# Retiming of the opening phase (weight loads, splits, first row units), of the early-gate buffer and of the first feed-forward units

A Trainium2 kernel in raw Bass, reviewed for correctness before it was run.

## The reference

~~~python
import math
import jax, jax.numpy as jnp
from jax import lax
import numpy as np
D_MODEL = 2048
BATCH = 1
SEQ = 256
DEPTH = 1
GLA_HEADS = 4
GLA_DK = D_MODEL // 2
GLA_DV = D_MODEL
GLA_HK = GLA_DK // GLA_HEADS
GLA_HV = GLA_DV // GLA_HEADS
GLA_RANK = 16
GLA_TAU = 16.0
GLA_CHUNK = 64
FOX_HEADS = 16
FOX_HD = D_MODEL // FOX_HEADS
FOX_BLOCK = 128
FOX_W = FOX_HEADS * FOX_HD
D_FF = 4 * D_MODEL
N_MOD = 6
EPS = 1e-6
IN_SIZES = (GLA_DK, GLA_DK, GLA_DV, GLA_DV, GLA_RANK,
            FOX_W, FOX_W, FOX_W, FOX_HEADS,
            D_MODEL, D_MODEL)
D_IN = 2 * GLA_DK + 2 * GLA_DV + GLA_RANK + 3 * FOX_W + FOX_HEADS + 2 * D_MODEL
kernel_name = "hybrid_gla_fox_adaln_block"
def _split_points():
    return [int(v) for v in np.cumsum(np.array(IN_SIZES))[:-1]]
def rms_norm(x, g):
    xf = x.astype(jnp.float32)
    y = xf * lax.rsqrt(jnp.mean(xf * xf, axis=-1, keepdims=True) + EPS)
    return (y * g.astype(jnp.float32)).astype(x.dtype)
def to_heads(t, n):
    b, s, _ = t.shape
    return t.reshape(b, s, n, -1).transpose(0, 2, 1, 3)
def merge_heads(t):
    b, h, s, d = t.shape
    return t.transpose(0, 2, 1, 3).reshape(b, s, h * d)
def gla_chunked(q, k, v, log_a):
    B, H, S, dk = q.shape
    dv = v.shape[-1]
    n_chunks = S // GLA_CHUNK
    def chunks(t):
        return t.astype(jnp.float32).reshape(B, H, n_chunks, GLA_CHUNK, t.shape[-1]).transpose(2, 0, 1, 3, 4)
    causal = jnp.tril(jnp.ones((GLA_CHUNK, GLA_CHUNK), dtype=bool))
    def step(state, inp):
        qc, kc, vc, lac = inp
        b = jnp.cumsum(lac, axis=-2)
        b_last = b[..., -1:, :]
        q_dec = qc * jnp.exp(b)
        attn = jnp.einsum('bhtd,bhsd->bhts', q_dec, kc * jnp.exp(-b))
        attn = jnp.where(causal, attn, 0.0)
        o = jnp.einsum('bhts,bhsv->bhtv', attn, vc) + jnp.einsum('bhtd,bhdv->bhtv', q_dec, state)
        k_dec = kc * jnp.exp(b_last - b)
        state = state * jnp.swapaxes(jnp.exp(b_last), -1, -2) + jnp.einsum('bhsd,bhsv->bhdv', k_dec, vc)
        return state, o
    state0 = jnp.zeros((B, H, dk, dv), jnp.float32)
    _, o = lax.scan(step, state0, (chunks(q), chunks(k), chunks(v), chunks(log_a)))
    return o.transpose(1, 2, 0, 3, 4).reshape(B, H, S, dv).astype(v.dtype)
def forgetting_attention(q, k, v, log_f):
    S = q.shape[2]
    scale = 1.0 / math.sqrt(q.shape[-1])
    cum = jnp.cumsum(log_f, axis=-1)
    outs = []
    for i in range(S // FOX_BLOCK):
        q0, end = i * FOX_BLOCK, (i + 1) * FOX_BLOCK
        qb = q[:, :, q0:end]
        kb, vb = k[:, :, :end], v[:, :, :end]
        s = jnp.einsum('bhtd,bhsd->bhts', qb, kb).astype(jnp.float32) * scale
        s = s + cum[:, :, q0:end, None] - cum[:, :, None, :end]
        qpos = jnp.arange(q0, end)[:, None]
        kpos = jnp.arange(end)[None, :]
        s = jnp.where(kpos <= qpos, s, -jnp.inf)
        p = jax.nn.softmax(s, axis=-1).astype(v.dtype)
        outs.append(jnp.einsum('bhts,bhsd->bhtd', p, vb))
    return jnp.concatenate(outs, axis=2)
def setup_inputs(seed: int = 0) -> dict:
    key = jax.random.key(seed)
    ks = jax.random.split(key, 20)
    f32 = jnp.float32
    nrm = lambda k, shape, s: jax.random.normal(k, shape, f32) * s
    D = D_MODEL
    return {
        "x": nrm(ks[0], (BATCH, SEQ, D), 1.0),
        "c": nrm(ks[1], (BATCH, D), 1.0),
        "w_ada": nrm(ks[2], (DEPTH, D, N_MOD * D), 0.5 * D ** -0.5),
        "b_ada": nrm(ks[3], (DEPTH, N_MOD * D), 0.01),
        "g_norm1": 1.0 + nrm(ks[4], (DEPTH, D), 0.05),
        "w_in": nrm(ks[5], (DEPTH, D, D_IN), D ** -0.5),
        "w_gla_a_up": nrm(ks[6], (DEPTH, GLA_RANK, GLA_DK), GLA_RANK ** -0.5),
        "b_gla_a": 1.0 + nrm(ks[7], (DEPTH, GLA_DK), 0.5),
        "g_gla_out": 1.0 + nrm(ks[8], (DEPTH, GLA_HV), 0.05),
        "b_fox_f": 2.0 + nrm(ks[9], (DEPTH, FOX_HEADS), 1.0),
        "w_proj_gla": nrm(ks[10], (DEPTH, GLA_DV, D), GLA_DV ** -0.5),
        "w_proj_fox": nrm(ks[11], (DEPTH, FOX_W, D), FOX_W ** -0.5),
        "w_out": nrm(ks[12], (DEPTH, D, D), D ** -0.5),
        "g_norm2": 1.0 + nrm(ks[13], (DEPTH, D), 0.05),
        "w_ff1": nrm(ks[14], (DEPTH, D, D_FF), D ** -0.5),
        "w_ff2": nrm(ks[15], (DEPTH, D_FF, D), D_FF ** -0.5),
        "g_final": 1.0 + nrm(ks[16], (D,), 0.05),
    }
def reference(x, c, w_ada, b_ada, g_norm1, w_in, w_gla_a_up, b_gla_a, g_gla_out, b_fox_f,
              w_proj_gla, w_proj_fox, w_out, g_norm2, w_ff1, w_ff2, g_final):
    cond = jax.nn.silu(c)
    split_pts = _split_points()
    for l in range(DEPTH):
        mod = (cond @ w_ada[l] + b_ada[l])[:, None, :]
        shift1, scale1, gate1, shift2, scale2, gate2 = jnp.split(mod, N_MOD, axis=-1)
        h = rms_norm(x, g_norm1[l]) * (1.0 + scale1) + shift1
        proj = h @ w_in[l]
        (gq, gk, gv, gg, ga_low, fq, fk, fv, f_logit, gate_a, gate_b) = jnp.split(proj, split_pts, axis=-1)
        log_a = jax.nn.log_sigmoid((ga_low @ w_gla_a_up[l] + b_gla_a[l]).astype(jnp.float32)) / GLA_TAU
        o_a = gla_chunked(to_heads(gq * (GLA_HK ** -0.5), GLA_HEADS), to_heads(gk, GLA_HEADS),
                          to_heads(gv, GLA_HEADS), to_heads(log_a, GLA_HEADS))
        o_a = merge_heads(rms_norm(o_a, g_gla_out[l])) * jax.nn.silu(gg)
        log_f = jax.nn.log_sigmoid((f_logit + b_fox_f[l]).astype(jnp.float32)).transpose(0, 2, 1)
        o_b = merge_heads(forgetting_attention(to_heads(fq, FOX_HEADS), to_heads(fk, FOX_HEADS),
                                               to_heads(fv, FOX_HEADS), log_f))
        merged = jax.nn.sigmoid(gate_a) * (o_a @ w_proj_gla[l]) + jax.nn.sigmoid(gate_b) * (o_b @ w_proj_fox[l])
        x = x + gate1 * (merged @ w_out[l])
        h2 = rms_norm(x, g_norm2[l]) * (1.0 + scale2) + shift2
        x = x + gate2 * (jnp.square(jax.nn.relu(h2 @ w_ff1[l])) @ w_ff2[l])
    return rms_norm(x, g_final)
_drawn_inputs = setup_inputs
def setup_inputs(seed=0):
    import zlib
    import numpy as np
    out = dict(_drawn_inputs(seed))
    spreads = {}
    factors = {'b_ada': 3.465, 'g_norm1': 4.654, 'g_gla_out': 8.0, 'g_norm2': 8.0}
    for name, (base, spread) in spreads.items():
        noise = np.random.default_rng([zlib.crc32(name.encode()), seed]).standard_normal(out[name].shape)
        drawn = base * np.exp(spread * noise) if base else spread * noise
        out[name] = __import__('jax').numpy.asarray(drawn.astype(out[name].dtype))
    for name, factor in factors.items():
        out[name] = (out[name] * factor).astype(out[name].dtype)
    return out
~~~

## The kernel before

This version passed the check below.

Parts that the change does not touch are left out, as marked.

~~~python
import concourse.bass as bass
from concourse import mybir
F32 = mybir.dt.float32
F32R = mybir.dt.float32r
ACT = mybir.ActivationFunctionType
ALU = mybir.AluOpType
AX_X = mybir.AxisListType.X
P = 128
D = 2048
S = 256
TT = S // P
KT = D // P
NB = 512
KU = 2
UG = KT // KU
LEAD = 3
RING = 5
WRING = 4
EPS = 1e-6
BIG = 3.4e38
HK, HV = 256, 512
CH = 64
NC = S // CH
RANK = 16
TAU = 16.0
FH, FD = 16, 128
FSC = FD ** -0.5
GSC = HK ** -0.5
C_GQ, C_GK, C_GV, C_GG, C_LOW = 0, 1024, 2048, 4096, 6144
C_FQ, C_FK, C_FV, C_FL, C_GA, C_GB = 6160, 8208, 10256, 12304, 12320, 14368
HEAD = [("gg", 0), ("gv", 0), ("fq", 0)]
EARLY = [("gb", 0)]
FOX = [("qk", 0), ("fk", 0), ("fv", 0)] + [(what, it) for it in range(1, 4) for what in ("fq", "fk", "fv")]
GLA = [(what, it) for it in range(1, 4) for what in ("qk", "gg", "gv")]
MIX = [(what, it) for it in range(4) for what in ("gb", "ob", "ga", "oa") if (what, it) not in EARLY]
OUT = [("out", n) for n in range(4)]
FF = [(what, 4 * it + n) for it in range(4) for what in ("up", "down") for n in range(4)]
NAME = HEAD + EARLY + FOX + GLA + MIX + OUT + FF
SEC = {name: s for s, name in enumerate(NAME)}
TURN = {name: n for n, name in enumerate(name for name in NAME if name[0] in ("fq", "fk", "qk", "up"))}
G_FOX = UG * len(HEAD + EARLY)
G_GLA = G_FOX + UG * len(FOX)
G_MIX = G_GLA + UG * len(GLA)
G_OUT = G_MIX + UG * len(MIX)
MIX_0 = G_MIX - UG * len(EARLY)
G_FF = G_OUT + UG * len(OUT)
NG = G_FF + UG * len(FF)
CHUNKS = (8, 8)
STARTS = [sum(CHUNKS[:_c]) for _c in range(len(CHUNKS))]
UNITS = [(name, (k0 + k) // KU) for k0, w in zip(STARTS, CHUNKS) for name in HEAD for k in range(0, w, KU)]
UNITS += [(name, u) for name in NAME[len(HEAD):] for u in range(UG)]
UNIT = {what: g for g, what in enumerate(UNITS)}
BANKS, USE = {}, {}
# ... lines 54 to 59 left out
FRING = 14
FIRST = 2 * len(CHUNKS)
PIECE = [(_n, _k) for _n in range(FIRST) for _k in range(KT)]
PIECES = len(PIECE)
P_LAST = [max(p for p in range(PIECES) if PIECE[p][0] == n) for n in range(FIRST)]
P_0 = [0] + [p + 1 for p in P_LAST]
def full(p):
    n, k = PIECE[p]
    return p > P_LAST[n] - 2 or (k % 4 != 1 if n else k in (0, 7))
def pieces_pe(p):
    return sum(not full(m) for m in range(p + 1))
def pe_group(n):
    own = [p for p in range(P_0[n], P_LAST[n] + 1) if not full(p)]
    return own[0], own[-1]
LOAD_AT = [15, 15, 15] + [17 + 7 * _i // 4 for _i in range(9)] + [32] + [33 + 4 * _i // 3 for _i in range(22)]
SHIFT_P = 55
FOX_EARLY = 2
LOADED, SPLIT, RUN = [0] * PIECES, [0] * PIECES, [0] * PIECES
for _g, _p in enumerate(LOAD_AT):
    for _r in range(_p, PIECES):
        LOADED[_r] = _g + 1
    for _r in range(max(_p + 2, KT), PIECES):
        SPLIT[_r] = _g + 1
    if _g < G_FOX + FOX_EARLY:
        for _r in range(max(LOAD_AT[_g | 1] + 3, KT + 1), PIECES):
            RUN[_r] = _g + 1
ADA0 = 2 * FIRST
RIDES = 8
ADA_COL = (3 * D, 3 * D + 2 * NB, 4 * D, 4 * D + 2 * NB, 2 * D, 2 * D + 2 * NB, 5 * D, 5 * D + 2 * NB)
GATE1 = 4
RIDE_AT = {}
MOD_AT = {}
SHIFTS = KT + UG
GB_SHIFTS = SHIFTS + UG
UP_SHIFTS = GB_SHIFTS + UG
SHIFT_Q = [G_FOX + n for n in (1, 3, 6, 8, 11, 13, 16, 18)]
SHIFT_GB = [G_GLA + 14 + 3 * n for n in range(UG)]
SHIFT_AT = {G_FOX + 22: 0, SHIFT_GB[-1] + 4: 3}
UP_FROM = MIX_0 + 34
def mods_before(m):
    return ADA0 + m + max(m - GATE1, 0)
def pieces_done(m, k):
    return 2 * (PIECES + m * KT + k + 1)
def sums_at(m, g):
    for h in range(1 if m < GATE1 else 2):
        MOD_AT[g + 2 * h] = (m, h)
    return g + (0 if m < GATE1 else 2)
def ride(m, g0, step, sums):
# ... lines 108 to 110 left out
def ride_all():
    for j, g in enumerate(SHIFT_Q):
        RIDE_AT[g] = ("w", j)
    for j, g in enumerate(SHIFT_GB):
        RIDE_AT[g] = ("w", SHIFTS + j)
    g, m, k, j, n, free = G_FOX + 4, 0, 0, UG, 0, 0
    while m < 6:
        if g in SHIFT_GB:
            g += 1
        if G_FOX + 24 <= g and j < SHIFTS and (n % 2 == 0 or g < free) or \
                UP_FROM <= g and GB_SHIFTS <= j < UP_SHIFTS and (n % 3 == 0 or g < free):
            RIDE_AT[g] = ("w", j)
            j += 1
# ... lines 124 to 137 left out
        n += 1
        g += 5 if g < G_FOX + 19 else 2 if g < G_GLA or g >= UP_FROM or n % 2 else 3
    assert j == UP_SHIFTS and not set(SHIFT_AT) & set(MOD_AT)
    return free
_g = max(ride_all(), G_OUT - 5)
_g = ride(6, _g, 2, G_FF + 13)
_g = ride(7, _g, 2, _g + 2 * KT)
def sums_before(g):
    return ADA0 + sum(a < g for a in MOD_AT), sum(a < g for a in SHIFT_AT)
LAST = ("down", 15)
G_LAST = NG - UG
# ... lines 149 to 155 left out
POS_G, POS_A, STREAM = {}, {}, []
# ... lines 157 to 163 left out
LANDED = []
# ... lines 165 to 167 left out
def build(nc, x, c, w_ada, b_ada, g_norm1, w_in, w_gla_a_up, b_gla_a, g_gla_out, b_fox_f,
# ... lines 169 to 192 left out
    slo = at("slo", [P, KT, CH], ro + 8192, F32R)
    r1 = region(KT * 2 * S * 4)
    oaT = at("oaT", [P, KT, 2, S], r1, F32R)
    x_in = at("x_in", [P, TT, D], r1)
    xT = at("xT", [P, KT, S], r1)
    ncrow = at("ncrow", [P, FH // 2, 3 * P], r1, F32R)
    xn = at("xn", [P, TT, D], r1 + 16384)
    rm = region(KT * S * 4)
    fq = at("fq", [P, 4, S], rm)
# ... lines 202 to 209 left out
    gt = region(15360)
    gq, gk, gv, gg = ([at(n + "0", shape, r1 + 16384 + o)] + [at(n, shape, gs + o)] * 3
                      for n, shape, o in (("gq", [P, 2, S], 0), ("gk", [P, 2, S], 2048),
                                          ("gv", [P, TT, NB], 4096), ("gg", [P, TT, NB], 8192)))
# ... lines 214 to 260 left out
    bi = new("bi", [33, NB])
    gout = at("gout", [P, HV], rm + 4096)
    modc = new("modc", [P, 4, KT])
    gcol = new("gcol", [P, 2, KT])
    cond = new("cond", [P, KT])
    vrow = at("vrow", [2 * KT, P], gs)
    ctmp = at("ctmp", [P, KT], gs + 512)
    ctm2 = at("ctm2", [P, KT], gs + 576)
    accv = at("accv", [P, 2, NB], gs)
    accq = at("accq", [P, NB], rm + 12288)
    accb = at("accb", [P, NB], rm + 12288)
    gbh = at("gbh", [P, TT, NB], r1 + 12288)
    wcol = at("wcol", [P, 4], gs + 6144)
    cumc = new("cumc", [P, TT, FH])
    bf = new("bf", [CH, 1])
    neghalf = new("neghalf", [P, 2])
    nst = new("nst", [P, 6, 2])
    nsq = new("nsq", [P, 4, TT])
    fst = new("fst", [P, 2, 6])
    ps = [nc.alloc_psum_tensor(f"ps{i}", [P, 512], F32) for i in range(8)]
    s_c = nc.alloc_semaphore("s_c")
    s_vrow = nc.alloc_semaphore("s_vrow")
    s_x = nc.alloc_semaphore("s_x")
    s_gout = nc.alloc_semaphore("s_gout")
    s_wup = nc.alloc_semaphore("s_wup")
    s_bf = nc.alloc_semaphore("s_bf")
    s_bi = nc.alloc_semaphore("s_bi")
    s_abi = nc.alloc_semaphore("s_abi")
    s_rowcum = nc.alloc_semaphore("s_rowcum")
    s_pick0 = nc.alloc_semaphore("s_pick0")
    s_pick = nc.alloc_semaphore("s_pick")
    s_xl = nc.alloc_semaphore("s_xl")
    s_gfin = nc.alloc_semaphore("s_gfin")
    s_out = nc.alloc_semaphore("s_out")
    s_small = nc.alloc_semaphore("s_small")
    s_fraw = [nc.alloc_semaphore(f"s_fraw{i}") for i in range(FRING)]
    s_bih = nc.alloc_semaphore("s_bih")
    s_row = nc.alloc_semaphore("s_row")
    s_raw = [nc.alloc_semaphore(f"s_raw{i}") for i in range(RING)]
    s_ident = nc.alloc_semaphore("s_ident")
    s_ones = nc.alloc_semaphore("s_ones")
    s_mask = nc.alloc_semaphore("s_mask")
    s_init = nc.alloc_semaphore("s_init")
    s_zero = nc.alloc_semaphore("s_zero")
    s_vt = nc.alloc_semaphore("s_vt")
    s_gcol = nc.alloc_semaphore("s_gcol")
    s_ce = nc.alloc_semaphore("s_ce")
    s_cd = nc.alloc_semaphore("s_cd")
    s_cond = nc.alloc_semaphore("s_cond")
    s_nss = nc.alloc_semaphore("s_nss")
    s_nsum = nc.alloc_semaphore("s_nsum")
    s_rd = nc.alloc_semaphore("s_rd")
    s_rrow = nc.alloc_semaphore("s_rrow")
    s_xg = nc.alloc_semaphore("s_xg")
    s_ya = nc.alloc_semaphore("s_ya")
    s_yo = nc.alloc_semaphore("s_yo")
    s_nms = nc.alloc_semaphore("s_nms")
    s_ny = nc.alloc_semaphore("s_ny")
    s_nr = nc.alloc_semaphore("s_nr")
    s_xna = nc.alloc_semaphore("s_xna")
    s_xnd = nc.alloc_semaphore("s_xnd")
    s_xt = nc.alloc_semaphore("s_xt")
    s_xte = nc.alloc_semaphore("s_xte")
    s_adp = nc.alloc_semaphore("s_adp")
    s_acol = nc.alloc_semaphore("s_acol")
    s_ap = nc.alloc_semaphore("s_ap")
    s_hh = nc.alloc_semaphore("s_hh")
    s_hl = nc.alloc_semaphore("s_hl")
    s_xg1 = nc.alloc_semaphore("s_xg1")
    s_wacc = nc.alloc_semaphore("s_wacc")
    s_wsum = nc.alloc_semaphore("s_wsum")
    s_wcol = nc.alloc_semaphore("s_wcol")
    s_wadd = nc.alloc_semaphore("s_wadd")
    s_silu = nc.alloc_semaphore("s_silu")
    s_gz0 = nc.alloc_semaphore("s_gz0")
    s_ada = nc.alloc_semaphore("s_ada")
    s_modmm = nc.alloc_semaphore("s_modmm")
    s_mod = nc.alloc_semaphore("s_mod")
    s_hi = nc.alloc_semaphore("s_hi")
    s_lo = nc.alloc_semaphore("s_lo")
    s_pe = nc.alloc_semaphore("s_pe")
    s_bank = nc.alloc_semaphore("s_bank")
    s_bk = [nc.alloc_semaphore(f"s_bk{i}") for i in range(6)]
    s_stage = nc.alloc_semaphore("s_stage")
    s_turn = nc.alloc_semaphore("s_turn")
    s_shi = nc.alloc_semaphore("s_shi")
    s_slo = nc.alloc_semaphore("s_slo")
    s_smm = nc.alloc_semaphore("s_smm")
    s_smt = nc.alloc_semaphore("s_smt")
    s_smd = nc.alloc_semaphore("s_smd")
    s_gl = nc.alloc_semaphore("s_gl")
    s_fz = nc.alloc_semaphore("s_fz")
    s_fa = nc.alloc_semaphore("s_fa")
    s_lf = nc.alloc_semaphore("s_lf")
    s_ft = nc.alloc_semaphore("s_ft")
    s_lft = nc.alloc_semaphore("s_lft")
    s_fc = nc.alloc_semaphore("s_fc")
    s_fcd = nc.alloc_semaphore("s_fcd")
    s_az = nc.alloc_semaphore("s_az")
    s_azd = nc.alloc_semaphore("s_azd")
    s_aza = nc.alloc_semaphore("s_aza")
    s_la = nc.alloc_semaphore("s_la")
    s_bt = nc.alloc_semaphore("s_bt")
    s_btd = nc.alloc_semaphore("s_btd")
    s_qk = nc.alloc_semaphore("s_qk")
    s_S = nc.alloc_semaphore("s_S")
    s_max = nc.alloc_semaphore("s_max")
    s_exp = nc.alloc_semaphore("s_exp")
    s_ri = nc.alloc_semaphore("s_ri")
    s_p = nc.alloc_semaphore("s_p")
    s_pt = nc.alloc_semaphore("s_pt")
    s_ptc = nc.alloc_semaphore("s_ptc")
    s_pv = nc.alloc_semaphore("s_pv")
    s_ob = nc.alloc_semaphore("s_ob")
    s_bh = nc.alloc_semaphore("s_bh")
    s_e = nc.alloc_semaphore("s_e")
    s_qd = nc.alloc_semaphore("s_qd")
    s_ga = nc.alloc_semaphore("s_ga")
    s_at = nc.alloc_semaphore("s_at")
    s_am = nc.alloc_semaphore("s_am")
    s_go = nc.alloc_semaphore("s_go")
    s_ss = nc.alloc_semaphore("s_ss")
    s_gms = nc.alloc_semaphore("s_gms")
    s_gy = nc.alloc_semaphore("s_gy")
    s_gnr = nc.alloc_semaphore("s_gnr")
    s_ot = nc.alloc_semaphore("s_ot")
    s_gt = nc.alloc_semaphore("s_gt")
    s_oa = nc.alloc_semaphore("s_oa")
    s_m = nc.alloc_semaphore("s_m")
    s_mtt = nc.alloc_semaphore("s_mtt")
    s_cvh = nc.alloc_semaphore("s_cvh")
    s_cvl = nc.alloc_semaphore("s_cvl")
    s_x2 = nc.alloc_semaphore("s_x2")
    s_act = nc.alloc_semaphore("s_act")
    s_acth = nc.alloc_semaphore("s_acth")
# ... lines 396 to 427 left out
    def bank_done(eng, name, h):
        if h == 0:
            eng.wait_ge(s_bank, SEC[name] + 1)
        else:
            eng.wait_ge(s_pe, UNIT[name, UG - 1] + 1)
    def emptied(name):
        return USE[name]
    with nc.Block() as block:
        @block.sync
        def _(sp):
# ... lines 438 to 442 left out
            def load_first(p):
                n, k = PIECE[p]
                col = n % 2 * 2 * NB + (D if n < 2 else 0)
                if p == P_0[n]:
                    if n:
                        sp.wait_ge(s_ada, 2 * (P_0[n - 1] + 1))
                    sp.dma_start(bih[0:1, :], b_ada[0:1, col:col + 2 * NB]).then_inc(s_bih, 16)
                if p >= FRING:
# ... lines 451 to 482 left out
            loaded = 0
            for p in range(PIECES):
                load_first(p)
                while loaded < LOADED[p]:
# ... lines 487 to 497 left out
        def _(pool):
# ... lines 499 to 508 left out
            nc.gpsimd.memset(gl[:], 1.0).then_inc(s_init, 1)
            pool.wait_ge(s_init, 2)
            nc.gpsimd.affine_select(out=ident[:], in_=ident[:], compare_op=ALU.not_equal, fill=1.0, base=0,
                                    pattern=[[-1, P]], channel_multiplier=1).then_inc(s_ident, 1)
# ... lines 513 to 516 left out
            for b in (0, 2):
                nc.gpsimd.affine_select(out=fm[:, b * P:b * P + P], in_=fm[:, b * P:b * P + P],
                                        compare_op=ALU.is_ge, fill=-1e30, base=0,
                                        pattern=[[-1, P]], channel_multiplier=1).then_inc(s_mask, 1)
            pool.wait_ge(s_mask, 6)
            nc.gpsimd.memset(tri16[0:CH, CH:P], 0.0).then_inc(s_mask, 1)
            def norm_pow(r):
                pool.wait_ge(s_nms, r + 1)
                nc.gpsimd.tensor_tensor(nst[:, 2, :], nst[:, 1, :], neghalf[:], ALU.pow).then_inc(s_ny, 1)
            def gla_pow(h):
                pool.wait_ge(s_gms, h + 1)
                nc.gpsimd.tensor_tensor(nst[:, 2, :], nst[:, 1, :], neghalf[:], ALU.pow).then_inc(s_gy, 1)
            norm_pow(0)
            pool.wait_ge(s_zero, 1)
            for j in range(UG):
                pool.wait_ge(s_pe, G_FOX - 3 + j)
                ks = slice(KU * j, KU * j + KU)
                nc.gpsimd.dma_start(small[:, ks, 0:RANK], w_in_v[:, ks, C_LOW:C_LOW + RANK]).then_inc(s_small, 16)
                nc.gpsimd.dma_start(small[:, ks, 32:32 + FH], w_in_v[:, ks, C_FL:C_FL + FH]).then_inc(s_small, 16)
            pool.wait_ge(s_hl, 2 * KT)
            nc.gpsimd.memset(ncrow[:].bitcast(F32), 0.0).then_inc(s_pick0, 1)
            pool.wait_ge(s_smd, 1)
            nc.gpsimd.memset(pick[:].bitcast(F32), 0.0).then_inc(s_pick0, 1)
            pool.wait_ge(s_pick0, 2)
            for a in range(2):
                nc.gpsimd.memset(pick[32 * a:32 * a + 2, a, :].bitcast(F32), 1.0).then_inc(s_pick, 1)
            pool.wait_ge(s_fcd, 4)
            for a in range(2):
                own = slice(a * FH // 2, (a + 1) * FH // 2)
# ... lines 546 to 551 left out
            for t in range(TT):
                pool.wait_ge(s_nms, 3 + t)
                nc.gpsimd.tensor_tensor(nst[:, 2, t:t + 1], nst[:, 1, t:t + 1], neghalf[:, 0:1], ALU.pow
                                        ).then_inc(s_ny, 1)
        @block.scalar
        def _(act):
# ... lines 558 to 574 left out
            def shift_hi(kt):
                act.wait_ge(s_mod, 6 if kt < 8 else 8)
                act.wait_ge(s_xg1, kt + 1)
                act.wait_ge(s_pe, UNIT[EARLY[-1], kt // KU] + 1)
                nc.scalar.activation(hT[:, kt, 0, :], xT[:, kt, :], ACT.Identity, bias=modc[:, 0, kt:kt + 1]
                                     ).then_inc(s_hh, 1)
            def hi(g):
# ... lines 582 to 584 left out
                if g >= NG - WRING:
                    act.wait_ge(s_pe, g - 2 * WRING + 1)
                elif g >= WRING and g < G_LAST:
                    act.wait_ge(s_pe, g - WRING + 1)
                nc.scalar.activation(parts(g)[0][:], raw[POS_G[g] % RING][:], ACT.Copy).then_inc(s_hi, 1)
            act.wait_ge(s_nr, 3)
# ... lines 591 to 754 left out
            for kt in range(8, KT):
                norm1_hi(kt)
                if kt % 4 == 3:
                    hi(12 + kt // 4 - 2)
            for g in range(14, G_FOX + LEAD):
                hi(g)
                if g < 22:
# ... lines 762 to 770 left out
            for kt in range(8, KT):
                shift_hi(kt)
                if kt == 11:
                    hi(G_FOX + LEAD)
            for it in range(4):
                for u in range(24):
                    if it or u:
                        hi(G_FOX + 24 * it + u + LEAD)
                    if it == 0 and u == 2:
                        act.wait_ge(s_hl, 2 * KT)
                        take(("gb", 0), tok(gbh), ACT.Copy)
                    if it == 0 and u == 5:
                        stage(("fq", 0), fqk_tok)
# ... lines 784 to 791 left out
                    fox_stage(it, u)
                    shift_silu(G_FOX + 24 * it + u)
                    if it:
                        fox_heads(it - 1, u)
# ... lines 796 to 806 left out
            for it in range(1, 4):
                for u in range(24):
                    hi(G_GLA + 24 * (it - 1) + u + LEAD)
                    shift_silu(G_GLA + 24 * (it - 1) + u)
                    if u == 0 and it == 1:
                        fox_stage(4, 0)
# ... lines 813 to 871 left out
            def norm2_hi(k):
                act.wait_ge(s_ap, k + 1)
                act.wait_ge(s_pe, G_FF)
                nc.scalar.activation(hT[:, k, 0, :], xT[:, k, :], ACT.Identity,
                                     bias=modc[:, 2, k:k + 1]).then_inc(s_hh, 1)
# ... lines 877 to 905 left out
            for it in range(4):
                for u in range(64):
                    for g in ahead(G_FF + 64 * it + u):
                        hi(g)
                    if it == 0 and u == 0:
                        part_squares(1, 3, 6, xn[:, 0, 0:NB])
                    if it == 0 and u == 1:
                        x2_evac(3)
                        for k in range(12, KT):
                            x2_hi(k)
                    if it == 0 and 3 <= u < 11:
                        for k in (2 * (u - 3), 2 * (u - 3) + 1):
                            norm2_hi(k)
                    if u in (8, 16, 24, 32) and 4 * it + u // 8 > 1:
                        relu(4 * it + u // 8 - 1)
                    if u in (12, 20, 28, 36):
                        ff_hi(4 * it + u // 8 - 1)
                    if it == 3 and u in (41, 49, 57):
                        part_squares(2, u // 8 - 5, 32 + 2 * (u // 8 - 5), junk[:])
            for t in range(TT):
                part_squares(2, 3, 32 + 6, junk[:], [t])
                act.wait_ge(s_nr, 9 + 3 * t)
                act.wait_ge(s_xg, 2)
                nc.scalar.activation(xl[:, t, 0:D // 2], xl[:, t, 0:D // 2], ACT.Copy,
                                     scale=nst[:, 5, t:t + 1]).then_inc(s_ya, 1)
        @block.vector
        def _(dve):
            V = nc.vector
# ... lines 934 to 964 left out
            def ada_first(p):
                n, k = PIECE[p]
                a, b = first[p % FRING], acch[:, n % 2, :]
                dve.wait_ge(s_fraw[p % FRING], 16 * (p // FRING + 1))
                if p == P_0[n]:
                    dve.wait_ge(s_bih, n * 16 + 16)
                    if n > 1:
# ... lines 972 to 987 left out
            def norm1_lo(kt):
                dve.wait_ge(s_hh, kt + 1)
                V.scalar_tensor_tensor(hT[:, kt, 1, :], xT[:, kt, :], gcol[:, 0, kt:kt + 1],
                                       hT[:, kt, 0, :].bitcast(F32), ALU.mult, ALU.subtract).then_inc(s_hl, 1)
            def shift_lo(kt):
                dve.wait_ge(s_hh, KT + kt + 1)
                V.scalar_tensor_tensor(hT[:, kt, 1, :], xT[:, kt, :], modc[:, 0, kt:kt + 1],
                                       hT[:, kt, 0, :].bitcast(F32), ALU.add, ALU.subtract).then_inc(s_hl, 1)
            def lo(g):
                if g >= NG:
                    return
                dve.wait_ge(s_hi, g + 1)
                top, rest = parts(g)
                V.tensor_tensor(rest[:], raw[POS_G[g] % RING][:], top[:].bitcast(F32), ALU.subtract).then_inc(s_lo, 1)
            def norm1_chunk(c, split):
                mod_first(c)
                blk = slice(8 * c, 8 * c + 8)
                dve.wait_ge(s_mod, 2 * c + 2)
                V.scalar_tensor_tensor(gcol[:, 0, blk], modc[:, 1, blk], 1.0, gcol[:, 0, blk],
                                       ALU.add, ALU.mult).then_inc(s_acol, 1)
                dve.wait_ge(s_acol, c + 1)
                dve.wait_ge(s_xte, 8)
                for kt in range(8 * c, 8 * c + 8):
                    norm1_lo(kt)
                    if kt % 4 == 3:
                        lo(split)
                        split += 1
                return split
            split = 0
            for p in range(PIECES):
                ada_first(p)
                if p == 2:
                    norm_mean(2, s_nss, s_nms, D)
                if p == 4:
                    newton(s_ny, 1, s_nr, 0)
                    V.tensor_scalar(xn[:, 0, :], x_in[:, 0, :], nst[:, 5, 0:1], None, ALU.mult).then_inc(s_xnd, 1)
                if p == P_0[1]:
                    lo(split)
                    split = norm1_chunk(0, split + 1)
                if p == P_0[2]:
                    split = norm1_chunk(1, split)
                if p == P_0[3]:
                    mod_first(2)
                    dve.wait_ge(s_mod, 6)
                if SHIFT_P <= p < SHIFT_P + 8:
                    shift_lo(p - SHIFT_P)
                while split < SPLIT[p]:
                    lo(split)
                    split += 1
            mod_first(3)
            dve.wait_ge(s_mod, 8)
            for kt in range(8, KT):
                shift_lo(kt)
                if kt == 11:
                    lo(G_FOX + LEAD)
            def shift_piece(j, pos):
                r = raw[pos % RING]
# ... lines 1045 to 1065 left out
            def shift_add(g):
# ... lines 1067 to 1083 left out
                if n == 3:
                    dve.wait_ge(s_e, 6)
                    for t in range(TT):
                        dve.wait_ge(s_bk[bank(("gb", 0), t)], emptied(("gb", 0)))
                        i = V.tensor_tensor(gz[:, t, :], gbh[:, t, :], ps[7][:], ALU.add)
                    i.then_inc(s_wadd, 1)
                    return
# ... lines 1091 to 1172 left out
            def fox_scores(n):
# ... lines 1174 to 1177 left out
                for b, sl in enumerate(halves):
                    dve.wait_ge(s_S, n * 2 + (b + 1))
                    V.tensor_reduce(fst[:, n % 2, b:b + 1], fs[:, n % 2, sl], AX_X, ALU.max,
                                    negate=True).then_inc(s_max, 1)
            def fox_norm(n):
# ... lines 1183 to 1223 left out
            def gla_mask(h):
                dve.wait_ge(s_at, h * 3 + 3)
                diag = am[:, 0:3:2, :]
                for n, (mask, op) in enumerate(((mhi, ALU.min), (mlo, ALU.max))):
                    V.tensor_tensor(diag, diag, mask[:].unsqueeze(1).broadcast_to([P, 2, P]), op).then_inc(s_am, 1)
                    dve.wait_ge(s_am, h * 2 + (n + 1))
# ... lines 1230 to 1232 left out
                dve.wait_ge(s_bk[bank(("gg", h), 1)], emptied(("gg", h)))
                dve.wait_ge(s_gout, 16)
                dve.wait_ge(s_silu, 1)
                for t in range(TT):
                    V.scalar_tensor_tensor(ot[:, t, :], ps[5 + t][:], nst[:, 5, t:t + 1], gout[:],
                                           ALU.mult, ALU.mult).then_inc(s_ot, 1)
                for t in range(TT):
                    dve.wait_ge(s_ot, h * 4 + (t + 1))
                    V.tensor_tensor(ot[:, t, :], ot[:, t, :], gg[h][:, t, :], ALU.mult).then_inc(s_ot, 1)
            def gla_split(h, t):
                dve.wait_ge(s_gt, h * 2 + (t + 1))
                if h == 1:
                    dve.wait_ge(s_wadd, 4)
                o = ps[4 + t][:].rearrange("p (k n) -> p k n", k=4)
                top = oaT[:, h * 4:h * 4 + 4, 0, t * P:t * P + P]
                V.tensor_scalar(top, o, 1.0, None, ALU.mult).then_inc(s_oa, 1)
                dve.wait_ge(s_oa, h * 4 + (2 * t + 1))
                V.tensor_tensor(oaT[:, h * 4:h * 4 + 4, 1, t * P:t * P + P], o, top.bitcast(F32),
                                ALU.subtract).then_inc(s_oa, 1)
            def gla_head(h, u):
                if u == 0:
                    gla_decays(h)
                if u == 2:
# ... lines 1256 to 1273 left out
            for it in range(4):
                for u in range(24):
                    g = G_FOX + 24 * it + u
                    if it or u:
                        lo(g + LEAD)
                    mod(g)
                    shift_add(g)
# ... lines 1281 to 1296 left out
            for it in range(1, 4):
                for u in range(24):
                    g = G_GLA + 24 * (it - 1) + u
                    lo(g + LEAD)
                    mod(g)
                    shift_add(g)
# ... lines 1303 to 1328 left out
            for it in range(4):
                for u in range(0 if it else UG, 32):
                    g = MIX_0 + 32 * it + u
                    lo(g + LEAD)
                    mod(g)
                    shift_add(g)
# ... lines 1335 to 1355 left out
            def x2_lo(k):
                dve.wait_ge(s_hh, 2 * KT + k + 1)
                V.scalar_tensor_tensor(obT[:, k, 1, :], xT[:, k, :], gcol[:, 1, k:k + 1],
                                       obT[:, k, 0, :].bitcast(F32), ALU.mult, ALU.subtract).then_inc(s_hl, 1)
            def norm2_apply(k):
                dve.wait_ge(s_hl, 2 * KT + k + 1)
                V.scalar_tensor_tensor(xT[:, k, :], xT[:, k, :], gcol[:, 1, k:k + 1], ps[6][:, 0:S],
                                       ALU.mult, ALU.mult).then_inc(s_ap, 1)
            def norm2_lo(k):
                dve.wait_ge(s_hh, 3 * KT + k + 1)
                V.scalar_tensor_tensor(hT[:, k, 1, :], xT[:, k, :], modc[:, 2, k:k + 1],
                                       hT[:, k, 0, :].bitcast(F32), ALU.add, ALU.subtract).then_inc(s_hl, 1)
            def norm2(u):
                if u == 0:
                    last_sum(1, 10)
                    newton(s_ny, 2, s_nr, 3)
                    for t in range(TT):
                        V.tensor_scalar(rdiag[:, t, :], ident[:], nst[:, 5, t:t + 1], None, ALU.mult).then_inc(s_rd, 1)
                if u == 1:
                    for k in range(12, KT):
                        x2_lo(k)
                if u == 3:
                    dve.wait_ge(s_rrow, 1)
                if 3 <= u < 11:
                    for k in (2 * (u - 3), 2 * (u - 3) + 1):
                        norm2_apply(k)
                if 4 <= u < 12:
                    for k in (2 * (u - 4), 2 * (u - 4) + 1):
                        norm2_lo(k)
            for u in range(32):
                g = G_OUT + u
                if u == 31:
                    part_sums(1)
                    residual(("out", 3), gate1, 3, [0])
                lo(g + LEAD)
                mod(g)
                if u == 0:
# ... lines 1393 to 1404 left out
            def ff_first():
# ... lines 1406 to 1410 left out
                for t in range(TT):
                    dve.wait_ge(s_stage, TT * TURN["up", 0] + t + 1)
                    V.scalar_tensor_tensor(t5[:, t, :], t5[:, t, :], 0.0, t5[:, t, :], ALU.max, ALU.mult
                                           ).then_inc(s_act, 1)
            def ff_sq(n):
# ... lines 1416 to 1427 left out
                                    oaT[:, 4 * b:4 * b + 4, 0, t * P:t * P + P].bitcast(F32), ALU.subtract
                                    ).then_inc(s_bk[bank(("up", n), t)], 1)
            def final_gain(n):
                dve.wait_ge(s_gfin, 16)
                dve.wait_ge(s_nss, 10 + 2 * n + 2)
                cols = slice(n * NB, (n + 1) * NB)
                V.tensor_tensor(xl[:, :, cols], xl[:, :, cols],
                                gfin[:, cols].unsqueeze(1).broadcast_to([P, TT, NB]), ALU.mult).then_inc(s_xg, 1)
            for it in range(4):
                for u in range(64):
                    g = G_FF + 64 * it + u
                    for n in ahead(g):
                        lo(n)
                    mod(g)
                    if it == 0 and u < 12:
                        norm2(u)
                    if u == 0 and it:
                        residual(("down", 4 * it - 1), gate2, 3)
                    if u in (8, 16, 24, 32):
                        ff_sq(4 * it + u // 8 - 1)
                    if u in (12, 20, 28, 36):
                        ff_lo(4 * it + u // 8 - 1)
                    if u in (40, 48, 56):
                        residual(("down", 4 * it + u // 8 - 5), gate2, u // 8 - 5)
                    if it == 3 and u in (43, 51, 59):
                        final_gain(u // 8 - 5)
                    ada(g)
            q = slice(D // 2, D // 2 + NB)
            c3 = slice(3 * NB, D)
            part_sums(2)
            for t in range(TT):
                col = slice(t, t + 1)
# ... lines 1460 to 1467 left out
        def _(pe):
            T = nc.tensor
# ... lines 1470 to 1549 left out
            def token_unit(name, u, src, ready=None, rows=range(TT)):
# ... lines 1551 to 1566 left out
                if 1 in rows:
                    i.then_inc(s_pe, 1)
            pe.wait_ge(s_vrow, 32)
            pe.wait_ge(s_ident, 1)
# ... lines 1571 to 1573 left out
            def row_unit(g):
                name, u = UNITS[g]
                if g == 0:
                    pe.wait_ge(s_xte, 8)
                rows = 0 if g < G_FOX else KT
                token_unit(name, u, hT, lambda kt, hl: pe.wait_ge(s_hl if hl else s_hh, rows + kt + 1))
            run = 0
            for p in range(PIECES):
                ada_first(p)
                if p in P_LAST:
# ... lines 1584 to 1729 left out
            for it in range(4):
                for u in range(24):
                    mod(G_FOX + 24 * it + u)
                    shift_sum(G_FOX + 24 * it + u)
                    if it:
                        fox_heads(it - 1, u)
                    else:
                        if u == 11:
                            small_cols()
                        if u == 13:
                            decay_logits()
                        if u == 16:
                            forget_turn()
                        if u == 18:
                            forget_sums()
                        if u == 20:
                            decay_sums()
                    if it == 0 and u == 7:
                        turn(("fq", 0), fqk_tok)
                    if u == 10:
                        turn(("fq", it) if it else ("qk", 0), fqk_tok)
                    if u == 18:
                        turn(("fk", it), fqk_tok)
                    if u < 8:
                        ready = (lambda kt, hl: pe.wait_ge(s_hl if hl else s_hh, KT + kt + 1)) if it == 0 else None
                        if it or u >= FOX_EARLY:
                            token_unit(("fq", it) if it else ("qk", 0), u, hT, ready)
                    elif u < 16:
                        token_unit(("fk", it), u - 8, hT)
# ... lines 1759 to 1769 left out
            for it in range(1, 4):
                for u in range(24):
                    mod(G_GLA + 24 * (it - 1) + u)
                    shift_sum(G_GLA + 24 * (it - 1) + u)
                    if it == 1:
                        fox_heads(3, u)
# ... lines 1776 to 1823 left out
            def norm2_rows():
                for t in range(TT):
                    pe.wait_ge(s_rd, t + 1)
                    i = T.matmul(ps[6][:, t * P:t * P + P], ones[:], rdiag[:, t, :], start=True, stop=True)
                i.then_inc(s_rrow, 1)
            def split_up(n):
                for t in range(TT):
                    pe.wait_ge(s_bk[bank(("up", n), t)], emptied(("up", n)))
            for it in range(4):
                for u in range(64):
                    mod(G_FF + 64 * it + u)
                    if it == 0 and u == 2:
                        x2_turn(3)
                    if it == 0 and u == 4:
                        norm2_rows()
                    if u in (11, 19, 27, 35):
                        turn(("up", 4 * it + u // 8 - 1), t5)
                    if u < 32:
                        n = 4 * it + u // 8
                        rows = (2 + n) * KT
                        ready = (lambda kt, hl: pe.wait_ge(s_hl if hl else s_hh, rows + kt + 1)) if n < 2 else None
                        token_unit(("up", n), u % 8, hT if n else obT, ready)
                    else:
                        ready = None
                        if u < 40:
                            ready = (lambda kt, hl: split_up(4 * it + kt // 4))
                        if 4 * it + u // 8 - 4 < 15:
# ... lines 1851 to 1854 left out
NAMES = ["x", "c", "w_ada", "b_ada", "g_norm1", "w_in", "w_gla_a_up", "b_gla_a", "g_gla_out", "b_fox_f",
         "w_proj_gla", "w_proj_fox", "w_out", "g_norm2", "w_ff1", "w_ff2", "g_final"]
def kernel(**inputs):
# ... lines 1858 to 1862 left out
    for name in NAMES:
        a = np.ascontiguousarray(inputs[name])
        arrays[f"in_{name}"] = a
        args.append(nc.dram_tensor(f"in_{name}", a.shape, mybir.dt.from_np(a.dtype), kind="ExternalInput").ap())
    args.append(nc.dram_tensor("out_0", (1, S, D), F32, kind="ExternalOutput").ap())
# ... lines 1868 to 1871 left out
~~~

## The change

The change smooths the opening phase, in which 64 modulation pieces share the load queue and VectorE with the first weight units. Weight loads now come at one even pace (`17 + 10 * _i // 7`), the first two row units start at piece 16, and the chunk-0 normalisation runs ahead of piece 16's own work. The shift halves are issued two per piece, and the early `gb` result moves to a part of `oaT` that is free until head 3, so its riding shift sums can be spread over the GLA phase. In the feed-forward phase the norm-2 applies move ahead of the weight splits, and the first square, split and turn each move one unit later.

~~~diff
--- before.py
+++ after.py
@@ -70,19 +70,19 @@
     return sum(not full(m) for m in range(p + 1))
 def pe_group(n):
     own = [p for p in range(P_0[n], P_LAST[n] + 1) if not full(p)]
     return own[0], own[-1]
-LOAD_AT = [15, 15, 15] + [17 + 7 * _i // 4 for _i in range(9)] + [32] + [33 + 4 * _i // 3 for _i in range(22)]
-SHIFT_P = 55
+LOAD_AT = [15, 15, 15] + [17 + 10 * _i // 7 for _i in range(32)]
+SHIFT_P = 56
 FOX_EARLY = 2
 LOADED, SPLIT, RUN = [0] * PIECES, [0] * PIECES, [0] * PIECES
 for _g, _p in enumerate(LOAD_AT):
     for _r in range(_p, PIECES):
         LOADED[_r] = _g + 1
     for _r in range(max(_p + 2, KT), PIECES):
         SPLIT[_r] = _g + 1
     if _g < G_FOX + FOX_EARLY:
-        for _r in range(max(LOAD_AT[_g | 1] + 3, KT + 1), PIECES):
+        for _r in range(KT if _g < 2 else LOAD_AT[_g | 1] + 3, PIECES):
             RUN[_r] = _g + 1
 ADA0 = 2 * FIRST
 RIDES = 8
 ADA_COL = (3 * D, 3 * D + 2 * NB, 4 * D, 4 * D + 2 * NB, 2 * D, 2 * D + 2 * NB, 5 * D, 5 * D + 2 * NB)
@@ -92,9 +92,9 @@
 SHIFTS = KT + UG
 GB_SHIFTS = SHIFTS + UG
 UP_SHIFTS = GB_SHIFTS + UG
 SHIFT_Q = [G_FOX + n for n in (1, 3, 6, 8, 11, 13, 16, 18)]
-SHIFT_GB = [G_GLA + 14 + 3 * n for n in range(UG)]
+SHIFT_GB = [G_GLA + 14 + 6 * n for n in range(UG)]
 SHIFT_AT = {G_FOX + 22: 0, SHIFT_GB[-1] + 4: 3}
 UP_FROM = MIX_0 + 34
 def mods_before(m):
     return ADA0 + m + max(m - GATE1, 0)
@@ -268,9 +268,9 @@
     ctm2 = at("ctm2", [P, KT], gs + 576)
     accv = at("accv", [P, 2, NB], gs)
     accq = at("accq", [P, NB], rm + 12288)
     accb = at("accb", [P, NB], rm + 12288)
-    gbh = at("gbh", [P, TT, NB], r1 + 12288)
+    gbh = at("gbh", [P, TT, NB], r1 + 28672)
     wcol = at("wcol", [P, 4], gs + 6144)
     cumc = new("cumc", [P, TT, FH])
     bf = new("bf", [CH, 1])
     neghalf = new("neghalf", [P, 2])
@@ -528,9 +528,9 @@
                 nc.gpsimd.tensor_tensor(nst[:, 2, :], nst[:, 1, :], neghalf[:], ALU.pow).then_inc(s_gy, 1)
             norm_pow(0)
             pool.wait_ge(s_zero, 1)
             for j in range(UG):
-                pool.wait_ge(s_pe, G_FOX - 3 + j)
+                pool.wait_ge(s_pe, G_FOX + j // 2)
                 ks = slice(KU * j, KU * j + KU)
                 nc.gpsimd.dma_start(small[:, ks, 0:RANK], w_in_v[:, ks, C_LOW:C_LOW + RANK]).then_inc(s_small, 16)
                 nc.gpsimd.dma_start(small[:, ks, 32:32 + FH], w_in_v[:, ks, C_FL:C_FL + FH]).then_inc(s_small, 16)
             pool.wait_ge(s_hl, 2 * KT)
@@ -917,9 +917,9 @@
                         for k in (2 * (u - 3), 2 * (u - 3) + 1):
                             norm2_hi(k)
                     if u in (8, 16, 24, 32) and 4 * it + u // 8 > 1:
                         relu(4 * it + u // 8 - 1)
-                    if u in (12, 20, 28, 36):
+                    if u in (20, 28, 36) or u == (12 if it else 13):
                         ff_hi(4 * it + u // 8 - 1)
                     if it == 3 and u in (41, 49, 57):
                         part_squares(2, u // 8 - 5, 32 + 2 * (u // 8 - 5), junk[:])
             for t in range(TT):
@@ -1014,24 +1014,25 @@
                         split += 1
                 return split
             split = 0
             for p in range(PIECES):
+                if p == P_0[1]:
+                    lo(split)
+                    split = norm1_chunk(0, split + 1)
                 ada_first(p)
                 if p == 2:
                     norm_mean(2, s_nss, s_nms, D)
                 if p == 4:
                     newton(s_ny, 1, s_nr, 0)
                     V.tensor_scalar(xn[:, 0, :], x_in[:, 0, :], nst[:, 5, 0:1], None, ALU.mult).then_inc(s_xnd, 1)
-                if p == P_0[1]:
-                    lo(split)
-                    split = norm1_chunk(0, split + 1)
                 if p == P_0[2]:
                     split = norm1_chunk(1, split)
                 if p == P_0[3]:
                     mod_first(2)
                     dve.wait_ge(s_mod, 6)
-                if SHIFT_P <= p < SHIFT_P + 8:
-                    shift_lo(p - SHIFT_P)
+                if SHIFT_P <= p < SHIFT_P + 4:
+                    for kt in (2 * (p - SHIFT_P), 2 * (p - SHIFT_P) + 1):
+                        shift_lo(kt)
                 while split < SPLIT[p]:
                     lo(split)
                     split += 1
             mod_first(3)
@@ -1240,9 +1241,9 @@
                     dve.wait_ge(s_ot, h * 4 + (t + 1))
                     V.tensor_tensor(ot[:, t, :], ot[:, t, :], gg[h][:, t, :], ALU.mult).then_inc(s_ot, 1)
             def gla_split(h, t):
                 dve.wait_ge(s_gt, h * 2 + (t + 1))
-                if h == 1:
+                if h == 3:
                     dve.wait_ge(s_wadd, 4)
                 o = ps[4 + t][:].rearrange("p (k n) -> p k n", k=4)
                 top = oaT[:, h * 4:h * 4 + 4, 0, t * P:t * P + P]
                 V.tensor_scalar(top, o, 1.0, None, ALU.mult).then_inc(s_oa, 1)
@@ -1364,22 +1365,23 @@
             def norm2_lo(k):
                 dve.wait_ge(s_hh, 3 * KT + k + 1)
                 V.scalar_tensor_tensor(hT[:, k, 1, :], xT[:, k, :], modc[:, 2, k:k + 1],
                                        hT[:, k, 0, :].bitcast(F32), ALU.add, ALU.subtract).then_inc(s_hl, 1)
-            def norm2(u):
+            def norm2_early(u):
+                if u == 3:
+                    dve.wait_ge(s_rrow, 1)
+                if 3 <= u < 11:
+                    for k in (2 * (u - 3), 2 * (u - 3) + 1):
+                        norm2_apply(k)
+            def norm2_late(u):
                 if u == 0:
                     last_sum(1, 10)
                     newton(s_ny, 2, s_nr, 3)
                     for t in range(TT):
                         V.tensor_scalar(rdiag[:, t, :], ident[:], nst[:, 5, t:t + 1], None, ALU.mult).then_inc(s_rd, 1)
                 if u == 1:
                     for k in range(12, KT):
                         x2_lo(k)
-                if u == 3:
-                    dve.wait_ge(s_rrow, 1)
-                if 3 <= u < 11:
-                    for k in (2 * (u - 3), 2 * (u - 3) + 1):
-                        norm2_apply(k)
                 if 4 <= u < 12:
                     for k in (2 * (u - 4), 2 * (u - 4) + 1):
                         norm2_lo(k)
             for u in range(32):
@@ -1435,18 +1437,20 @@
                                 gfin[:, cols].unsqueeze(1).broadcast_to([P, TT, NB]), ALU.mult).then_inc(s_xg, 1)
             for it in range(4):
                 for u in range(64):
                     g = G_FF + 64 * it + u
+                    if it == 0:
+                        norm2_early(u)
                     for n in ahead(g):
                         lo(n)
                     mod(g)
                     if it == 0 and u < 12:
-                        norm2(u)
+                        norm2_late(u)
                     if u == 0 and it:
                         residual(("down", 4 * it - 1), gate2, 3)
-                    if u in (8, 16, 24, 32):
+                    if u in (16, 24, 32) or u == (8 if it else 9):
                         ff_sq(4 * it + u // 8 - 1)
-                    if u in (12, 20, 28, 36):
+                    if u in (20, 28, 36) or u == (12 if it else 13):
                         ff_lo(4 * it + u // 8 - 1)
                     if u in (40, 48, 56):
                         residual(("down", 4 * it + u // 8 - 5), gate2, u // 8 - 5)
                     if it == 3 and u in (43, 51, 59):
@@ -1743,9 +1747,9 @@
                         if u == 18:
                             forget_sums()
                         if u == 20:
                             decay_sums()
-                    if it == 0 and u == 7:
+                    if it == 0 and u == 8:
                         turn(("fq", 0), fqk_tok)
                     if u == 10:
                         turn(("fq", it) if it else ("qk", 0), fqk_tok)
                     if u == 18:
@@ -1835,9 +1839,9 @@
                     if it == 0 and u == 2:
                         x2_turn(3)
                     if it == 0 and u == 4:
                         norm2_rows()
-                    if u in (11, 19, 27, 35):
+                    if u in (19, 27, 35) or u == (11 if it else 12):
                         turn(("up", 4 * it + u // 8 - 1), t5)
                     if u < 32:
                         n = 4 * it + u // 8
                         rows = (2 + n) * KT
~~~

## The check

The check is the build for the chip, then a run in the instruction-level simulator with its race detector on. The run must end, and the outputs must be finite and agree with the reference within bounds. The ways it can end:

A. it passes
B. a data race: two accesses to the same memory (SBUF, PSUM or DRAM) that nothing orders, a PSUM bank conflict among them
C. a semaphore race: a wait that different increments can meet, or an increment or clear that is not ordered with a wait and can change what the wait sees
D. deadlock or hang: instructions wait on each other for ever, whether the build finds the cycle, the simulator stops, or the run times out
E. NaN or inf turns up in an output or on the way
F. wrong values: finite, but they differ from the reference by more than the check allows
G. a read of memory that was never written or still holds another tile's data, or an access out of bounds
H. the build refuses the kernel: no space, an operand or instruction that the hardware rules do not allow, or a check of the builder such as low-precision accumulation
I. the chip stops the program with an error

## The review, before the run

The riskiest edit is `LOAD_AT`, because `LOADED`, `SPLIT` and `RUN` all derive from it, while ScalarE's opening order has fixed indices that the change does not touch.

**Split schedule against ScalarE's order.** `SPLIT[r]` counts the units with `max(LOAD_AT[g] + 2, 16) <= r`.
- Old table: `LOAD_AT[10]` = 29, `LOAD_AT[11]` = 31, `LOAD_AT[12]` = 32. So `SPLIT[31]` = 11 and VectorE had run `lo(0)` to `lo(10)` before piece 32.
- New table: for g = 11, i = 8, 17 + 80//7 = 28. For g = 12, i = 9, 17 + 90//7 = 29. For g = 13, i = 10, 17 + 100//7 = 31. So `SPLIT[30]` = 12 and `SPLIT[31]` = 13.

VectorE therefore issues `lo(12)` at the end of piece 31. It begins `dve.wait_ge(s_hi, g + 1)`, that is `s_hi >= 13`, which needs ScalarE's `hi(12)`.

ScalarE issues `hi(12)` only inside `for kt in range(8, KT): norm1_hi(kt)`, through `hi(12 + kt // 4 - 2)` at kt = 11. That places it behind `norm1_hi(8)` to `norm1_hi(11)`. The body of `norm1_hi` is not shown. It must write the high half of `xT * gcol`, since `norm1_lo` subtracts that half from the same product. Columns 8 to 15 of `gcol[:, 0, :]` become final only in `norm1_chunk(1, split)`, which increments `s_acol` to 2. VectorE calls that at `if p == P_0[2]`, piece 32.

The cycle is:
- VectorE at piece 31 waits for `hi(12)`.
- `hi(12)` stands behind `norm1_hi(8)` in ScalarE's stream.
- `norm1_hi(8)` waits for VectorE's piece 32.

Each engine runs its own stream in order, so neither can step past its wait. Calling `norm1_chunk(1)` before `ada_first(31)` would not help by itself, because its scale columns come from pieces 16 to 31. The old table kept `lo(11)` and `lo(12)` inside chunk 1, after `norm1_lo(11)` and `norm1_lo(15)`, where the matching high halves were reachable.

**First row units at piece 16.** `RUN[16]` = 2. Units 0 and 1 need kt 0 to 3 and splits 0 and 1. VectorE supplies these in `lo(split)` and `norm1_chunk(0, split + 1)`, now before `ada_first(16)`. TensorE's modulation sum for group 0 comes at piece 15. No cycle here.

**Weight ring.** `hi(11)` needs `s_pe >= 8`. Units 6 and 7 run at piece `LOAD_AT[7] + 3` = 25, before `lo(11)` at piece 30. Safe.

**`shift_lo`.** Pieces 56 to 59 with two each still cover kt 0 to 7 once. They come after the `s_mod >= 6` wait at piece 48. Safe.

**`gbh`.** Bytes 28672 to 32767 of `r1` lie within its 32768 bytes. They begin where `gg0` ends (16384 + 8192 + 4096) and fall in head 3's part of `oaT` (from 24576). The reader's completion is now required by `if h == 3: dve.wait_ge(s_wadd, 4)`. The old `xn` data there is consumed in the opening phase. Reasonable.

**`SHIFT_GB`.** The last ride is G_GLA + 56 and the sum is at G_GLA + 60, inside the GLA phase. The assertion that `SHIFT_AT` and `MOD_AT` are disjoint depends on hidden lines, so a small build risk remains.

**Small loads.** Eight waits from `G_FOX` to `G_FOX + 3` on `s_pe` are reachable before `small_cols()` at u = 11. Safe.

**Feed-forward.** `norm2_early` applies precede `norm2_late` splits in the same unit. At u = 3 it waits for `s_rrow`, whose inputs `rdiag` are made at u = 0. `ff_sq`, `ff_lo`, `ff_hi` and `turn` for the first up section all move by one unit together. Counts are unchanged.

Shapes, dtypes and arithmetic do not change, so numerics are a minor concern. The place deserving least trust is the new `LOAD_AT` line, through `SPLIT[31]` = 13 against ScalarE's fixed `hi(12)`.

A 5%, B 2%, C 1%, D 88%, E 0.5%, F 1%, G 0.5%, H 1.5%, I 0.5%

Forecast: D.

## The result

The version deadlocked.

~~~text
DeadlockException: Deadlock detected!
simulate(): machine quiescent with 10 timeline(s) still parked — deadlock:
  core 0 I-1993: parked on SemWait { wait: SyncWait { sync_type: semaphore, id: 177, ant_name: Some("s_pe"), wait_mode: sem_ge_imm, wait_value: Some(32), wait_reg: None }, receive_overhead_ns: 8 }
  core 0 I-2124: parked on SemWait { wait: SyncWait { sync_type: semaphore, id: 161, ant_name: Some("s_acol"), wait_mode: sem_ge_imm, wait_value: Some(2), wait_reg: None }, receive_overhead_ns: 8 }
  core 0 I-2126: parked on DeviceAcquire { device: Engine { engine: Activation, component: WAIT_STAGE }, role: OTHER, parts: DeviceParts { mask: 65535, mode: 0 } }
  core 0 I-2128: parked on DeviceAcquire { device: Engine { engine: Activation, component: WAIT_STAGE }, role: OTHER, parts: DeviceParts { mask: 65535, mode: 0 } }
  core 0 I-2130: parked on DeviceAcquire { device: Engine { engine: Activation, component: WAIT_STAGE }, role: OTHER, parts: DeviceParts { mask: 65535, mode: 0 } }
  core 0 I-2132: parked on DeviceAcquire { device: Engine { engine: Activation, component: WAIT_STAGE }, role: OTHER, parts: DeviceParts { mask: 65535, mode: 0 } }
  core 0 I-298: parked on SemWait { wait: SyncWait { sync_type: semaphore, id: 176, ant_name: Some("s_lo"), wait_mode: sem_ge_imm, wait_value: Some(13), wait_reg: None }, receive_overhead_ns: 0 }
  core 0 I-4975: parked on SemWait { wait: SyncWait { sync_type: semaphore, id: 175, ant_name: Some("s_hi"), wait_mode: sem_ge_imm, wait_value: Some(13), wait_reg: None }, receive_overhead_ns: 7 }
  core 0 I-4977: parked on DeviceAcquire { device: Engine { engine: DVE, component: WAIT_STAGE }, role: OTHER, parts: DeviceParts { mask: 65535, mode: 0 } }
  core 0 I-8326: parked on SemWait { wait: SyncWait { sync_type: semaphore, id: 176, ant_name: Some("s_lo"), wait_mode: sem_ge_imm, wait_value: Some(13), wait_reg: None }, receive_overhead_ns: 12 }
  Core 0: DVE waits for ACT, ACT waits for DVE.
  Core 0: DVE is stuck at I-4975 (TensorTensor, kernel.py:1001): s_hi (Sem175) is 12 and must be >= 13. ACT I-2133 (Activation, kernel.py:589) would add 1, but comes 5 instructions after I-2124, where ACT is stuck; 595 more instructions would add to it.
  Core 0: ACT is stuck at I-2124 (Activation, kernel.py:569): s_acol (Sem161) is 1 and must be >= 2. DVE I-4983 (TensorScalarPtr, kernel.py:1006) would add 1, but comes 6 instructions after I-4975, where DVE is stuck; 1 more instruction would add to it.
[cut]
~~~

## The repair

A later version passed the same check. Against the failing version:

~~~diff
--- before.py
+++ after.py
@@ -72,19 +72,19 @@
     own = [p for p in range(P_0[n], P_LAST[n] + 1) if not full(p)]
     return own[0], own[-1]
 LOAD_AT = [15, 15, 15] + [17 + 10 * _i // 7 for _i in range(32)]
 SHIFT_P = 56
 FOX_EARLY = 2
 LOADED, SPLIT, RUN = [0] * PIECES, [0] * PIECES, [0] * PIECES
 for _g, _p in enumerate(LOAD_AT):
     for _r in range(_p, PIECES):
         LOADED[_r] = _g + 1
-    for _r in range(max(_p + 2, KT), PIECES):
+    for _r in range(max(_p + 2, KT if _g < 12 else 2 * KT), PIECES):
         SPLIT[_r] = _g + 1
     if _g < G_FOX + FOX_EARLY:
         for _r in range(KT if _g < 2 else LOAD_AT[_g | 1] + 3, PIECES):
             RUN[_r] = _g + 1
 ADA0 = 2 * FIRST
 RIDES = 8
 ADA_COL = (3 * D, 3 * D + 2 * NB, 4 * D, 4 * D + 2 * NB, 2 * D, 2 * D + 2 * NB, 5 * D, 5 * D + 2 * NB)
 GATE1 = 4
 RIDE_AT = {}
~~~

## Why

**The fault.** The new line `LOAD_AT = [15, 15, 15] + [17 + 10 * _i // 7 for _i in range(32)]` feeds `SPLIT`. That table tells VectorE after which piece to run `lo(g)`. Unit 12 now splits one piece too early.

The units explain why 12 matters. `CHUNKS` is (8, 8), `HEAD` has three sections and `KU` is 2, so each chunk holds 3 × 4 = 12 units. Units 0 to 11 use kt 0 to 7, and unit 12 is the first of the second chunk. ScalarE issues `hi(12)` through `hi(12 + kt // 4 - 2)` at kt = 11, after `norm1_hi(8)` to `norm1_hi(11)`.

The old table gave unit 11 load piece 31 and unit 12 load piece 32. `SPLIT[31]` was therefore 11, and `norm1_chunk(1, split)` itself issued `lo(11)` and `lo(12)`, each after four `norm1_lo` calls. The new table gives unit 11 piece 28 and unit 12 piece 29. With `max(_p + 2, KT)`, `SPLIT[30]` is 12 and `SPLIT[31]` is 13.

**Order of the streams.**
- VectorE: `lo(12)` at the end of piece 31, then `ada_first(32)`, then `norm1_chunk(1, split)`, whose `gcol` update raises `s_acol` to 2.
- ScalarE: `hi(11)`, then an activation waiting for `s_acol` 2, then `hi(12)`.

VectorE waits for `hi(12)`, which lies behind ScalarE's stuck activation. That activation waits for the `gcol` update, which lies behind `lo(12)`. The tool says so: `s_hi (Sem175) is 12 and must be >= 13`, and `s_acol (Sem161) is 1 and must be >= 2`. It places ScalarE's increment 5 instructions after its stuck one, and VectorE's 6 after its own.

The other parked waits look like victims. Two want `s_lo` 13, the count to which `lo(12)` would bring it. One wants `s_pe` 32, which equals the first value of `G_FOX + j // 2` because `G_FOX` is 8 × 4 = 32. The message does not print their engines, so that pairing is inferred.

**The repair.** One line changes: `max(_p + 2, KT if _g < 12 else 2 * KT)`. No unit from 12 on can be split through `SPLIT` before piece 32. `SPLIT[31]` becomes 12, and VectorE reaches piece 32 without touching `hi(12)`. There `norm1_chunk(1, 12)` raises `s_acol`. It then runs `norm1_lo(8)` to `norm1_lo(11)` and `lo(12)`, then `norm1_lo(12)` to `norm1_lo(15)` and `lo(13)`. This is ScalarE's order, where `hi(12)` follows kt = 11 and `hi(13)` follows kt = 15. The cycle is removed, not hidden, and the repaired version passed.

The repair keeps the new `LOAD_AT`, so the earlier loads are harmless by themselves. Only the split table derived from them was wrong. Everything else in the change stayed in the passing version: the earlier `RUN[16]`, `norm1_chunk(0, ...)` ahead of `ada_first(16)`, the doubled `shift_lo`, the `gbh` move, `SHIFT_GB`, the pool waits, `turn(("fq", 0), fqk_tok)` at u = 8 and the feed-forward shifts. None of it caused the stop. Moving `norm1_chunk(1)` ahead of `ada_first(32)` would not have helped, because the blocked `lo(12)` is in piece 31.

**Not settled.** The body of `norm1_hi` is left out. The message shows an `s_acol` wait at line 569 ahead of `hi(12)`, but does not name the kt. A value of 2 and the distance of five instructions fit kt = 8.

## On a chip

A chip would hang too: the Trainium skill's overview page says each engine has its own instruction stream and the engines synchronise only through semaphores, so neither engine could get past its wait. Its page on debugging hangs lists an unsatisfiable set of semaphore waits as a cause, and an execute that outlives the timeout ends in `NRT_TIMEOUT` or status 1204. No chip run is shown.

## The review in hindsight

The review named the fault and the letter. The deciding step was to evaluate the derived table with numbers, "`SPLIT[30]` = 12 and `SPLIT[31]` = 13", and to hold it against an index that ScalarE's code fixes, `hi(12 + kt // 4 - 2)` at kt = 11. It then asked where VectorE raises what ScalarE stands on, and found it in piece 32, after the blocked split.

It inferred the `s_acol` wait inside the hidden `norm1_hi` from the matching `norm1_lo`, and said that the body was not shown. The tool message confirmed the semaphore and both values.

The places it closed as safe (`RUN[16]`, the weight ring, `gbh`, the small loads, the feed-forward shift) stayed unchanged in the version that passed. It did not relate the 12 to the order of the units: three head sections of four units make the first chunk exactly units 0 to 11, the bound the repair writes as `_g < 12`.

## What to carry to other kernels

When a schedule table changes, evaluate every table derived from it at the phase boundaries, and compare it with the engines whose order is written out with fixed indices. For each early wait, find the producing instruction in the other engine's stream and check that nothing in front of it waits for something later in the first stream. Here the load could move ahead of the boundary and the step that consumes it could not, so the two may need separate bounds.
